# A trunk of pooling mixer, attention and two gated convolutional feed-forward blocks

A Trainium2 kernel in Tile, and a series of changes to it. Each change is traced through the code, then its result is given.

The work is a list of units: each unit with a source takes a block of weight rows, which a `nc.sync` DMA loads into a `raw` tile and which is split into high and low `F32R` parts before TensorE multiplies it into PSUM banks of the eight-slot tag `ps`. A row group handled with seven products (`mk_seven(kind, j)`) takes two units, the second of kind "b", and the last unit of a group is followed by its `post`, which evacuates the banks with ScalarE and VectorE, at once or through `later`. `later(n, fn)` defers vector work, block transposes and attention outputs until n further units have been issued, so an entry that falls due in a unit runs ahead of the `post` of that unit. Under `tc.manual_schedule()` the order of the code is the order on each engine. The semaphores for tile dependencies and slot reuse are generated, and many tags have a single slot, so a tile can wait for the last reader of the one before it.

## The inputs

The reference program's inputs, by name, type and shape:

~~~text
x: float32 [1, 256, 2048]
pool_w_in: float32 [1, 2048, 2048]
pool_w_grp: float32 [1, 4, 512, 512]
pool_scale: float32 [1, 2048]
pool_w_out: float32 [1, 2048, 2048]
attn_w_q: float32 [1, 2048, 2048]
attn_w_o: float32 [1, 2048, 2048]
shared_w_k: float32 [2048, 2048]
shared_w_v: float32 [2048, 2048]
ffn_w_up: float32 [2, 2048, 11008]
ffn_conv_w: float32 [2, 3, 11008]
ffn_conv_b: float32 [2, 11008]
ffn_w_down: float32 [2, 5504, 2048]
ln1_g: float32 [2, 2048]
ln1_b: float32 [2, 2048]
ln2_g: float32 [2, 2048]
ln2_b: float32 [2, 2048]
~~~

## The kernel

This version passes the check below. Parts that the changes do not touch are left out, as marked.

~~~python
import math
from contextlib import ExitStack
import concourse.bass as bass
import concourse.tile as tile
from concourse import mybir
from concourse._compat import with_exitstack
from concourse.masks import make_identity
F32 = mybir.dt.float32
F32R = mybir.dt.float32r
I32 = mybir.dt.int32
AF = mybir.ActivationFunctionType
OP = mybir.AluOpType
AX = mybir.AxisListType
D = 2048
T = 256
P = 128
NQ = 4
FF = 5504
NF = FF // P
ALPHA = 4.0 ** 0.25
EPS = 1e-5
SP_AHEAD = 3
WARM = 5
WARM2 = 2
LD_AHEAD = 5
NEG = -1e30
@with_exitstack
def trunk(ctx: ExitStack, tc: tile.TileContext, x, pool_w_in, pool_w_grp, pool_scale, pool_w_out,
# ... lines 29 to 31 left out
    V, A, PE = nc.vector, nc.scalar, nc.tensor
    ctx.enter_context(tc.manual_schedule())
    const = ctx.enter_context(tc.tile_pool(name="const", bufs=1))
    rawp = ctx.enter_context(tc.tile_pool(name="rawp", bufs=3))
    wp = ctx.enter_context(tc.tile_pool(name="wp", bufs=SP_AHEAD + 1))
    xcp = ctx.enter_context(tc.tile_pool(name="xcp", bufs=7))
    hp = ctx.enter_context(tc.tile_pool(name="hp", bufs=5))
    lnp = ctx.enter_context(tc.tile_pool(name="lnp", bufs=1))
    psp = ctx.enter_context(tc.tile_pool(name="psp", bufs=8, space=bass.MemoryType.PSUM))
    def bank(nm):
        return psp.tile([P, 512], F32, name=nm, tag="ps")
# ... lines 43 to 46 left out
    def pieces(i, nk):
        return [slice(k, k + 1) for k in range(nk)] if i < 4 else [slice(0, nk)]
    def do_load(i, part=None):
        src = units[i][0]
        if src is None:
            return
        nk, n = src.shape[0] // P, src.shape[1]
        if not part:
            raw[i] = rawp.tile([P, nk, n], F32, name=f"raw{i}", tag="raw")
        rows = src.rearrange("(k p) n -> p k n", p=P)
        ks = pieces(i, nk)
        for s in ks if part is None else ks[1:] if part else ks[:1]:
            nc.sync.dma_start(raw[i][:, s], rows[:, s])
    def do_split(i):
# ... lines 61 to 64 left out
        wh[i] = wp.tile(shape, F32R, name=f"wh{i}", tag="wh")
        wl[i] = wp.tile(shape, F32R, name=f"wl{i}", tag="wl")
# ... lines 67 to 72 left out
    def split_sums(i, kind):
        h = wh[i] = wp.tile([P, 4, 512], F32R, name=f"wh{i}", tag="wh")
        l = wl[i] = wp.tile([P, 4, 512], F32R, name=f"wl{i}", tag="wl")
# ... lines 76 to 92 left out
    def ahead(i):
        while state["loaded"] < min(len(units), i + LD_AHEAD + 1):
            do_load(state["loaded"])
            state["loaded"] += 1
        n = max(0, min(i - 1, SP_AHEAD) if i > 2 else 0)
        while state["split"] < min(len(units), i + n + 1):
            do_split(state["split"])
            state["split"] += 1
    def later(n, fn):
        if n == 0:
            fn()
        else:
            pending.append([n, fn])
# ... lines 106 to 123 left out
    XW = T + 2
# ... lines 125 to 150 left out
    def group(w, r0s, c0, ncol, xqs, post, mode="ab", mids=(), shifted=False):
        ps = []
        for j, (r0, nr) in enumerate(r0s):
            last = j == len(r0s) - 1
            units.append((w[r0:r0 + nr, c0:c0 + ncol],
                          mm_quad(xqs[j], ps, j == 0, last, mode, mids[j] if j < len(mids) else None, shifted),
                          (lambda: post(ps)) if last else None))
    def group_tm(w, r0s, c0, ncol, xqs, post, apart=False, seven=(), early=None):
        ps, held = [], []
        def leave():
            early(*ps[2:4])
        def opened():
            ps.extend([bank("t0"), bank("t1")])
            if seven:
                ps.extend([bank("s2"), bank("s3")])
        opening, closing = (min(seven), max(seven)) if seven else (None, None)
        def mk_seven(kind, j):
# ... lines 168 to 172 left out
                def a(k, t):
                    return lambda hl, kk: x[:, k + kk, hl, t * P:t * P + P]
                def sm(i):
                    return lambda hl, kk: sums[i][hl][:, kk, :]
# ... lines 177 to 189 left out
            return go
        def go_t(h, l, q, t, j, to=None, c=slice(0, 512)):
            nk = h.shape[1]
            s = slice(t * P, t * P + P)
            to = ps[t] if to is None else to
            for k in range(nk):
                xh, xl = q[:, k, 0, s], q[:, k, 1, s]
                PE.matmul(to, xh, h[:, k, c], start=j == 0 and k == 0, stop=False)
                PE.matmul(to, xh, l[:, k, c], start=False, stop=False)
                PE.matmul(to, xl, h[:, k, c], start=False, stop=j == len(r0s) - 1 and k == nk - 1)
# ... lines 200 to 219 left out
        def done():
            if not apart:
                post(0, ps[0])
                if len(seven) < len(r0s):
                    post(1, ps[1])
                else:
                    post(1, ps[1], 0)
                for y, z in ST.pop("onto", ()):
                    nc.gpsimd.dma_start(y, z, accum_op=OP.add)
# ... lines 229 to 236 left out
    def quad_tile(nm):
        return xcp.tile([P, 4, 2, XW], F32R, name=nm, tag="xc")
    def lo_part(dst, src, n):
        V.tensor_tensor(dst[:, 0:n, 1, :T], src, dst[:, 0:n, 0, :T].bitcast(F32), OP.subtract)
    def split_act(dst, src):
        n = src.shape[1]
        A.copy(dst[:, 0:n, 0, :T], src)
        lo_part(dst, src, n)
    rows4 = [(512 * j, 512) for j in range(4)]
    pools = {}
    H, XC, XP, ST = {}, {}, {}, {}
    vec, cvec, gbx = [], [], {}
    ident = const.tile([P, P], F32, name="ident")
    onesd = const.tile([P, P], F32, name="onesd")
    neg1 = const.tile([P, P], F32R, name="neg1")
    ones4 = const.tile([P, P], F32R, name="ones4")
    epst = const.tile([P, 1], F32, name="epst")
    inv = const.tile([P, 1, 16], F32, name="inv")
    cnt = const.tile([P, 3, P], F32, name="cnt")
    negm = const.tile([P, 3, P], F32, name="negm")
    xsrcs = [lambda j=j: XC[j] for j in range(4)]
    psrcs = [lambda j=j: XP[j] for j in range(4)]
    def resid_last(c, first, lay, which, after):
        def post(ps):
            for m in range(4):
# ... lines 262 to 282 left out
    def square(q, m):
        if m == 0:
            ST["sq"] = lnp.tile([P, 4, T], F32, name="sq", tag="sq")
        A.activation(ST["sq"][:, m:m + 2], H[q][:, m:m + 2], AF.Square)
    def fold(src, acc, nm, dt=F32):
        t2 = lnp.tile([P, 2, T], F32, name="fold2", tag="fold2")
        V.tensor_tensor(t2, src[:, 0:2, :], src[:, 2:4, :], OP.add)
        t1 = lnp.tile([P, T], dt, name=nm, tag=nm if acc is None and dt == F32 else "f1")
        V.tensor_tensor(t1, t2[:, 0, :], t2[:, 1, :], OP.add)
        if acc is None:
            return t1
        V.tensor_tensor(acc, acc, t1, OP.add)
        return acc
    def folds(q):
        ST["S"] = fold(H[q], ST["S"], "S")
        ST["Q"] = fold(ST["sq"], ST["Q"], "Q")
    def stats(q):
        square(q, 0)
        square(q, 2)
        folds(q)
    def shift(s, first, lay, which):
        ps = bank("shift")
        PE.matmul(ps[:, :T], ones4, s, start=True, stop=True)
        cs = lnp.tile([P, T], F32R, name="cs", tag="cs")
# ... lines 307 to 310 left out
        def one():
            V.tensor_tensor(H[0], H[0], cb, OP.subtract)
            if first:
                pre(1)
            stats(0)
        def two():
            xp(0, lay, which)
            if first:
                pre(2)
                pre(3)
        def pre(q):
            V.scalar_tensor_tensor(H[q], H[q], ALPHA, cb, op0=OP.mult, op1=OP.subtract)
        later(1, one)
        later(2, two)
    def xp(q, lay, which):
        g0 = 32 * which
        XP[q] = t = quad_tile("xp")
        for m in range(4):
            g = vec[lay][:, g0 + 4 * q + m:g0 + 4 * q + m + 1]
            A.activation(t[:, m, 0, :T], H[q][:, m, :], AF.Copy, scale=g)
            V.scalar_tensor_tensor(t[:, m, 1, :T], H[q][:, m, :], g, t[:, m, 0, :T].bitcast(F32),
                                   op0=OP.mult, op1=OP.subtract)
        A.copy(t[:, :, :, T:], gbx[lay, which][:, 4 * q:4 * q + 4].bitcast(F32))
    def chain(ps, lay, which, after):
        PE.matmul(ps[:, :T], onesd, ST["S"], start=True, stop=True)
        PE.matmul(ps[:, T:], onesd, ST["Q"], start=True, stop=True)
        rm = lnp.tile([P, 4, T], F32, name="rm", tag="sq")
# ... lines 338 to 346 left out
        def norm(q):
            V.tensor_tensor(H[q], H[q], rb, OP.mult)
            V.tensor_tensor(H[q], H[q], mb, OP.subtract)
        def affine(q):
            XC[q] = quad_tile("xc")
            for m in range(4):
                j = 4 * q + m
                A.activation(H[q][:, m, :], H[q][:, m, :], AF.Identity,
                             scale=vec[lay][:, g0 + j:g0 + j + 1], bias=vec[lay][:, g0 + 16 + j:g0 + 17 + j])
            A.copy(XC[q][:, :, 0, :T], H[q])
        def lo(q):
            lo_part(XC[q], H[q], 4)
            if after is not None:
                later((8, 11, 14, 17)[q], lambda: after(q))
# ... lines 361 to 368 left out
    def norm_evac(ps, nb, dst):
        wgb = lnp.tile([P, 4, 2], F32, name="wgb", tag="wgb", bufs=2)
        for m in range(nb):
            A.copy(wgb[:, m, :], ps[m][:, T:XW])
        for m0 in range(0, nb, 2):
            ts = [(m, dst(m)) for m in range(m0, min(nb, m0 + 2))]
            for m, t in ts:
                V.tensor_tensor(t, ps[m][:, :T], ST["rs"], OP.mult)
            for m, t in ts:
                V.scalar_tensor_tensor(t, ST["mr"], wgb[:, m, 0:1], t, op0=OP.mult, op1=OP.subtract)
                A.activation(t, t, AF.Identity, scale=-1.0, bias=wgb[:, m, 1:2])
    def turns(mark, n, nb):
        a, b = units[mark:mark + n], units[mark + n:mark + n + nb]
        units[mark:mark + n + nb] = a[:n - 1] + b[:1] + a[n - 1:] + b[1:]
    def add_last(w, rows, srcs, first, lay, which, after=None):
        for c in range(4):
            group(w, rows, 512 * c, 512, srcs, resid_last(c, first, lay, which, after),
                  mode="a" if c == 3 else "ab", shifted=c > 0 and not first)
    PADW = 16
    pooled_q, mixed_q = {}, {}
    def pool_post(g):
        def post(ps):
            pp = pools["pool"]
            w = 2 << g
            p = pools["pb"][g % 2]
            for m in range(4):
                A.copy(p[:, m, PADW:], ps[m][:, :T])
                if g < 3:
                    V.tensor_tensor(p[:, m, PADW:], p[:, m, PADW:], ps[m][:, T:], OP.add)
            cur, lo, sh = p, 0, 1
            while sh < w:
                nxt = pp.tile([P, 4, PADW + T], F32, name="sw", tag="sw", bufs=2)
                V.tensor_tensor(nxt[:, :, lo + sh:], cur[:, :, lo + sh:], cur[:, :, lo:PADW + T - sh], OP.add)
                cur, lo, sh = nxt, lo + sh, 2 * sh
            po = pp.tile([P, 4, PADW + T], F32, name="po", tag="sw", bufs=2)[:, :, :T]
            n = w - 1
            e = pp.tile([P, 4, 16], F32, name="edge", tag="edge", bufs=2)
# ... lines 406 to 409 left out
            def two():
                pooled_q[g] = quad_tile("pooled")
                split_act(pooled_q[g], po)
            later(1, two)
        return post
    def grp_post(g):
        def post(ps):
            mixed_q[g] = t = quad_tile("mixed")
            for m in range(4):
                sc = vec[0][:, 64 + 4 * g + m:65 + 4 * g + m]
                A.activation(t[:, m, 0, :T], ps[m][:, :T], AF.Copy, scale=sc)
                V.scalar_tensor_tensor(t[:, m, 1, :T], ps[m][:, :T], sc, t[:, m, 0, :T].bitcast(F32),
                                       op0=OP.mult, op1=OP.subtract)
        return post
    XIN = {}
    def x_quad(q, halves=(0, 1)):
        xin = XIN
        if halves[0] == 0:
            H[q] = hp.tile([P, 4, T], F32, name="h", tag="h")
            XC[q] = quad_tile("xc")
        for half in halves:
            ps = bank("xT")
            for kk in range(2):
                for t in range(2):
                    k = 2 * half + kk
                    PE.transpose(ps[:, kk * T + t * P:kk * T + t * P + P], xin[q, t][:, k * P:(k + 1) * P], ident)
            pv2 = ps.rearrange("p (k t) -> p k t", k=2)
            s = slice(2 * half, 2 * half + 2)
            A.copy(XC[q][:, s, 0, :T], pv2)
            V.tensor_tensor(XC[q][:, s, 1, :T], pv2, XC[q][:, s, 0, :T].bitcast(F32), OP.subtract)
            before.setdefault(min(q + 1, 3), []).append(lambda s=s, pv2=pv2: A.copy(H[q][:, s, :], pv2))
    def add_in(g, mids=()):
        group(pool_w_in[0], rows4, 512 * g, 512, xsrcs, pool_post(g), mode="a" if g == 3 else "ab", mids=mids)
    def add_grp(g):
        group(pool_w_grp[0, g], [(0, 512)], 0, 512, [lambda: pooled_q[g]], grp_post(g), mode="a")
# ... lines 445 to 451 left out
    add_grp(1)
    mark = len(units)
    add_last(pool_w_out[0], [(512 * j, 512) for j in (3, 2, 1, 0)], [lambda j=j: mixed_q[j] for j in (3, 2, 1, 0)],
             True, 0, 0, after=lambda q: to_tokens(q))
    outs = units[mark:]
    del units[mark:]
    units.extend(outs[:2])
    add_grp(0)
    units.extend([outs[2], outs[4], outs[3]] + outs[5:])
    marks.append(len(units))
    def ffn(lay):
        w_up, w_dn = ffn_w_up[lay], ffn_w_down[lay]
        gq, gates, xs = {}, {}, {}
        chunks = [(0, 3), (3, 6), (6, 8), (8, 11)]
        every = (0, 1, 2, 3)
        sevens = {q: every for q in range(8)}
        sevens[0] = sevens[3] = (2, 3)
        sets = {0: "C", 1: "A", 2: "B", 3: "C", 4: "A", 5: "B", 6: "A", 7: "CB"[lay], 9: "A"}
        if lay == 1:
            sevens[9] = (0, 2)
        else:
            sevens[7] = (0, 1)
        free, done, own_at = {}, {}, {}
        def pads():
            u = pools["ffn"].tile([P, 4, 2 + T], F32, name="u", tag="t4")
            V.memset(u[:, :, 0:2], 0.0)
            return u
        def evac(ps, nb, mode):
            u = pads()
            if mode == "x":
                norm_evac(ps, nb, lambda m: u[:, m, 2:])
                return u
            for m in range(nb):
                A.copy(u[:, m, 2:], ps[m][:, T:])
                V.tensor_tensor(u[:, m, 2:], u[:, m, 2:], ps[m][:, :T], OP.add)
            return u
        def conv(u, blk0, nb, then, quick=False):
            cv = cvec[lay]
            c = pools["ffn"].tile([P, 4, T], F32, name="c", tag="t4")
            for m in range(nb):
                j = blk0 + m
                A.activation(c[:, m, :], u[:, m, 2:], AF.Identity, scale=cv[:, 2, j:j + 1], bias=cv[:, 3, j:j + 1])
            def tap(i, to):
                for m in range(nb):
                    j = blk0 + m
                    A.activation(to[:, m, :], u[:, m, i:i + T], AF.Copy, scale=cv[:, i, j:j + 1])
                V.tensor_tensor(c[:, :nb], c[:, :nb], to[:, :nb], OP.add)
            def second():
                tap(1, pools["ffn"].tile([P, 4, T], F32, name="a", tag="t4"))
            def third():
                tap(0, u[:, :, 0:T])
                then(c)
            for n, fn in ((1, second), (2, third)):
                later(0 if quick else n, fn)
        def gate_post(q, nb, mode):
            def post(ps):
                later(2 if mode == "x" else 0, lambda: gate_chain(q, nb, mode, ps))
            return post
        def gate_chain(q, nb, mode, ps):
                u = evac(ps, nb, mode)
                def gated(c):
                    def three():
                        A.activation(c[:, :nb], c[:, :nb], AF.Silu)
                        gates[q] = c
                    later(1, three)
                later(1, lambda: conv(u, 4 * q, nb, gated))
        def left_sums(q, s):
            where = sets[q]
            fp = pools["ffn"]
            pool, tag = {"A": (lnp, "sq"), "B": (hp, "h"), "C": (fp, "xsc")}[where]
            two = pool.tile([P, 2, 2, 2, P], F32R, name="xs01", tag=tag, bufs=1 if where == "C" else None)
            def apart():
                return [lnp.tile([P, 2, P], F32R, name=f"xs3{nm}", tag=nm) for nm in ("S", "Q")]
            if where == "B":
                one = apart()
            else:
                one = fp.tile([P, 2, 2, P], F32R, name="xs2", tag="xs" if where == "A" else "xsd", bufs=1)
                one = [one[:, 0], one[:, 1]]
            if len(sevens[q]) < 4 and q not in own_at:
                own = apart()
            else:
                own = [gq[q][:, 0:2, hl, P:T] for hl in range(2)]
            xs[q] = [[two[:, i, hl] for hl in range(2)] for i in range(2)] + [one, own]
            a11, a12, a21, a22 = (s[:, k:k + 2, t * P:t * P + P] for k, t in ((0, 0), (2, 0), (0, 1), (2, 1)))
            f = pools["ffn"].tile([P, 4, 2 + T], F32, name="f", tag="t4")[:, :, :T]
            d = [f[:, i].rearrange("p (k t) -> p k t", k=2) for i in range(4)]
            V.tensor_tensor(d[0], a21, a22, OP.add)
            V.tensor_tensor(d[1], d[0], a11, OP.subtract)
            V.tensor_tensor(d[2], a21, a11, OP.subtract)
            if q not in own_at:
                V.tensor_tensor(d[3], a12, d[1], OP.subtract)
            def rest():
                both = f[:, 0:2].rearrange("p s (k t) -> p s k t", k=2)
                halve([((two[:, :, 0], two[:, :, 1]), both), (one, d[2])] + [(own, d[3])] * (q not in own_at))
            def halve(vs):
                for v, src in vs:
                    A.copy(v[0], src)
                for v, src in vs:
                    V.tensor_tensor(v[1], src, v[0].bitcast(F32), OP.subtract)
            def last():
                f = pools["ffn"].tile([P, 4, 2 + T], F32, name="f", tag="t4")[:, :, :T]
                d = [f[:, i].rearrange("p (k t) -> p k t", k=2) for i in range(2)]
                for hl in range(2):
                    V.tensor_tensor(d[hl], gq[q][:, 2:4, hl, :P].bitcast(F32), two[:, 1, hl].bitcast(F32), OP.subtract)
                V.tensor_tensor(d[0], d[0], d[1], OP.add)
                halve([(own, d[0])])
            later(1, rest)
            if q in own_at:
                at(own_at[q], last)
        def val_post(q, nb, mode):
            def post(ps):
                later(1 if q == 0 else 0, lambda: val_chain(q, nb, mode, ps))
            return post
        def val_chain(q, nb, mode, ps):
            u = evac(ps, nb, mode)
            def valued(c):
                s = gates.pop(q)
                V.tensor_tensor(s[:, :nb], s[:, :nb], c[:, :nb], OP.mult)
                def three():
                    gq[q] = quad_tile("g")
                    split_act(gq[q], s[:, :nb])
                    if q in sevens:
                        left_sums(q, s)
                at(free.get(q, 0), three)
            after(done.get(q, 0) or state["done"] + (0 if q in (2, 5) or (q == 10 and lay == 0) else 1), lambda: conv(u, NF + 4 * q, nb, valued, q == 10))
        def after(u, fn):
            later(max(u - state["done"], 0), fn)
        def at(u, fn):
            later(max(u - state["done"], 1), fn)
        def up(q):
            nb = min(4, NF - 4 * q)
            x0 = q == 0
            mode = "x" if x0 else "ab"
            mark = len(units)
            group(w_up, rows4, 512 * q, nb * P, psrcs if x0 else xsrcs, gate_post(q, nb, mode),
                  mode=mode)
            group(w_up, rows4, FF + 512 * q, nb * P, xsrcs, val_post(q, nb, "ab"))
            us = units[mark:]
            del units[mark:]
            return us[:4], us[4:]
        def weave(us, ks):
            items = []
            for k in ks:
                if len(k) > 3 and k[3] == "b":
                    items[-1].append(k)
                else:
                    items.append([k])
            ends = []
            def put(item):
                units.extend(item)
                ends.append(len(units) - 1)
            for i, u in enumerate(us):
                if len(items) == 2 and i % 2 == 0:
                    put(items[i // 2])
                units.append(u)
                if len(items) > 2 and i > 0:
                    put(items[i - 1])
            return ends
        def down(n, last):
            qs = (7, 6) if n == 2 and lay == 0 else range(*chunks[n])
            rows = [(512 * q, min(512, FF - 512 * q)) for q in qs]
            srcs = [lambda q=q: gq[q] for q in qs]
            groups = []
            mark = len(units)
            for c in range(4):
                sv = {j: (lambda q=q: xs[q]) for j, q in enumerate(qs) if c in sevens.get(q, ())}
                group_tm(w_dn, rows, 512 * c, 512, srcs, tm_post(lay, n, c), apart=last and c == 3,
                         seven=sv, early=early_post(c, not last))
                groups.append(units[mark:])
                del units[mark:]
            return groups
        for q in range(3):
# ... lines 624 to 649 left out
    HT = {}
    def to_tokens(q):
        if q == 0:
            ST["hb"] = hp.tile([P, 4, T], F32, name="hb", tag="h")
        hb = ST["hb"]
        hf = hb.rearrange("p m t -> p (m t)")
        V.transpose(hf.rearrange("p (t m c) -> p m t c", t=2, m=4), H[q].rearrange("p m (t c) -> p m t c", t=2))
        def to():
            HT[q] = hp.tile([P, 4, T], F32, name="ht", tag="h").rearrange("p a t -> p (a t)").rearrange(
                "p (t c) -> p t c", t=2)
            return HT[q].rearrange("p t c -> p (t c)")
        moves(hf, to)
    def moves(fr, to):
        fr = fr.rearrange("p (k b j) -> p b k j", k=8, b=4)
        dst = []
        def part(i, n):
            if i == 0:
                dst.append(to().rearrange("p (k a j) -> p a k j", k=8, a=4))
            for ab in range(i, i + n):
                a, b = ab // 4, ab % 4
                nc.sync.dma_start(dst[0][32 * b:32 * b + 32, a], fr[32 * a:32 * a + 32, b])
        for k, (i, n) in enumerate(((0, 6), (6, 5), (11, 5))):
            later(k + 1, lambda i=i, n=n: part(i, n))
    def to_features(c):
        hb = hp.tile([P, 4, T], F32, name="hb", tag="h")
        hf = hb.rearrange("p m t -> p (m t)")
        V.transpose(hf.rearrange("p (m t c) -> p t m c", m=4, t=2), HT[c].rearrange("p t (m c) -> p t m c", m=4))
        def to():
            H[c] = hp.tile([P, 4, T], F32, name="h", tag="h")
            return H[c].rearrange("p m t -> p (m t)")
        moves(hf, to)
    def early_post(c, by_dma):
        def post(p16, p75):
            w = lnp.tile([P, 512], F32, name="w", tag="fold2")
            u = lnp.tile([P, 256], F32, name="u3", tag="f1")
# ... lines 685 to 689 left out
            if by_dma:
                u5 = lnp.tile([P, 256], F32, name="u5", tag="cs")
# ... lines 692 to 701 left out
    def tm_post(lay, n, c):
        parts = [slice(0, 256), slice(256, 512)]
        first, last = n == 0, n == 3
        def post(t, ps, half=None):
            y = HT[c][:, t, :]
            if lay == 0 and n == 2 and t == 1:
                later(3, lambda: to_features(c))
            if half is None and first:
# ... lines 710 to 715 left out
            else:
                V.tensor_tensor(y[:, parts[half]], y[:, parts[half]], ps[:, :256], OP.add)
            if not last:
                return
            if c == 0 and t == 0:
                ST["bn"] = lnp.tile([P, 2, 8, 6], F32, name="bn", tag="cs")
            for i in range(2) if half is None else (half,):
                V.bn_stats(ST["bn"][:, t, 2 * c + i, :], y[:, parts[i]])
            if c == 2 and t == 1:
                for nm, w in (("g", ln2_g), ("b", ln2_b)):
                    r = rawp.tile([P, 4, 512], F32, name=nm, tag="raw")
                    nc.sync.dma_start(r.rearrange("p a c -> p (a c)"), w[1:2, :].to_broadcast([P, D]))
                    ST[nm] = r
                later(2, early)
            if c == 3 and t == 0:
                finish0()
            if c == 3 and half == 1:
                finish1()
        def store(by, cc, t, c=slice(0, 512)):
            by.dma_start(out[0, t * P:(t + 1) * P, 512 * cc:512 * cc + 512][:, c], HT[cc][:, t, c])
        def early():
            for t in range(2):
                for cc in range(3):
                    z = HT[cc][:, t, :]
                    V.tensor_tensor(z, z, ST["g"][:, cc, :], OP.mult)
        def finish0():
            mv = lnp.tile([P, 6], F32, name="mv", tag="mv", bufs=2)
# ... lines 743 to 749 left out
            w = lnp.tile([P, 2, 512], F32, name="w", tag="sq")
            for cc in range(2):
                A.activation(z[cc], z[cc], AF.Copy, scale=mv[:, 3:4])
                V.scalar_tensor_tensor(w[:, cc, :], g[cc], mv[:, 4:5], b[cc], op0=OP.mult, op1=OP.add)
                nc.gpsimd.dma_start(z[cc], w[:, cc, :], accum_op=OP.add)
            V.scalar_tensor_tensor(z[3], z[3], mv[:, 3:4], b[3], op0=OP.mult, op1=OP.add)
            store(nc.sync, 3, 0)
            t = lnp.tile([P, 512], F32, name="w2", tag="fold2")
            V.scalar_tensor_tensor(t, g[2], mv[:, 4:5], b[2], op0=OP.mult, op1=OP.add)
            V.scalar_tensor_tensor(z[2], z[2], mv[:, 3:4], t, op0=OP.mult, op1=OP.add)
            for cc in (2, 0, 1):
                store(nc.sync, cc, 0)
        def finish1():
            mv = lnp.tile([P, 6], F32, name="mv", tag="mv", bufs=2)
            V.bn_aggr(mv[:, 0:2], ST["bn"][:, 1])
            z = [HT[cc][:, 1, :] for cc in range(4)]
            g, b = [ST["g"][:, cc, :] for cc in range(4)], [ST["b"][:, cc, :] for cc in range(4)]
            ps = [bank("gb") for cc in range(3)]
            for cc in range(3):
                PE.matmul(ps[cc], ident, b[cc], start=True, stop=False)
            A.activation(mv[:, 2:3], mv[:, 1:2], AF.Sqrt, bias=epst)
            V.reciprocal(mv[:, 3:4], mv[:, 2:3])
            V.scalar_tensor_tensor(mv[:, 4:5], mv[:, 0:1], -1.0, mv[:, 3:4], op0=OP.mult, op1=OP.mult)
            dg = lnp.tile([P, P], F32, name="dg", tag="f1")
            V.tensor_scalar(dg, ident, mv[:, 4:5], None, op0=OP.mult)
            for cc in range(3):
                PE.matmul(ps[cc], dg, g[cc], start=False, stop=True)
            V.scalar_tensor_tensor(z[3], z[3], mv[:, 0:1], g[3], op0=OP.subtract, op1=OP.mult)
            V.scalar_tensor_tensor(z[3], z[3], mv[:, 3:4], b[3], op0=OP.mult, op1=OP.add)
            store(nc.scalar, 3, 1)
            for cc in range(2):
                V.scalar_tensor_tensor(z[cc], z[cc], mv[:, 3:4], ps[cc], op0=OP.mult, op1=OP.add)
                store((nc.sync, nc.scalar)[cc], cc, 1)
            for by, c in zip((nc.sync, nc.scalar), parts):
                V.scalar_tensor_tensor(z[2][:, c], z[2][:, c], mv[:, 3:4], ps[2][:, c], op0=OP.mult, op1=OP.add)
                store(by, 2, 1, c)
        return post
    ffn(0)
    marks.append(len(units))
    scale = 1.0 / math.sqrt(P)
    qk, pr, oq, pT, vts = {}, {}, {}, {}, {}
    def v_tile(c):
        if c not in vts:
            vts[c] = pools["attn"].tile([P, 2, 512], F32, name="vt", tag="vt")
        return vts[c][:, 0, :], vts[c][:, 1, :]
    def v_post(c):
        def post(t, ps):
            v = v_tile(c)[t]
            if c > 0:
                V.tensor_tensor(v, v, ps, OP.add)
            elif t == 0:
                A.copy(v, ps)
            else:
                V.tensor_copy(v, ps)
            if t == 1 and c == 3:
                later(1, lambda: transposes(c, (0, 1)))
                later(2, lambda: transposes(c, (2, 3)))
                later(2, lambda: outputs(c, (0, 1)))
                later(3, lambda: outputs(c, (2, 3)))
        return post
    def v_early(c):
        def early(p16, p75):
            v0, v1 = v_tile(c)
            left, right = v0[:, :256], v0[:, 256:]
            A.copy(left, p16[:, :256])
            V.tensor_tensor(right, left, p16[:, 256:], OP.add)
            V.tensor_tensor(v1[:, :256], right, p75[:, :256], OP.add)
            V.tensor_tensor(right, right, p75[:, 256:], OP.add)
            V.tensor_tensor(v1[:, 256:], v1[:, :256], p75[:, 256:], OP.add)
        return early
    vsums = {}
    def v_sums(q, then):
        ap = pools["attn"]
        x = H[q]
        a11, a12, a21, a22 = (x[:, k:k + 2, t * P:t * P + P] for k, t in ((0, 0), (2, 0), (0, 1), (2, 1)))
        f = ap.tile([P, 4, T], F32, name="f", tag="k")
        d = [f[:, i].rearrange("p (k t) -> p k t", k=2) for i in range(4)]
        V.tensor_tensor(d[0], a21, a22, OP.add)
        V.tensor_tensor(d[1], d[0], a11, OP.subtract)
        V.tensor_tensor(d[2], a21, a11, OP.subtract)
        V.tensor_tensor(d[3], a12, d[1], OP.subtract)
        def rest():
            if q < 3:
                t = quad_tile("xsum")
                vsums[q] = [[t[:, i, hl, :T].rearrange("p (k t) -> p k t", k=2) for hl in range(2)] for i in range(4)]
                split_act(t, f)
                then()
                return
            w = lnp.tile([P, 2, T], F32R, name="vs0", tag="fold2")
            z = ap.tile([P, 2, T], F32R, name="vs3", tag="vs3")
            vs = [[w[:, 0], w[:, 1]], [z[:, 0], z[:, 1]]]
            for pair in (("S", "Q"), ("cs", "f1")):
                vs.append([lnp.tile([P, T], F32R, name=f"vs{nm}", tag=nm) for nm in pair])
            for i, v in enumerate(vs):
                A.copy(v[0], f[:, i])
            for i, v in enumerate(vs):
                V.tensor_tensor(v[1], f[:, i], v[0].bitcast(F32), OP.subtract)
            vsums[q] = [[u.rearrange("p (k t) -> p k t", k=2) for u in v] for v in vs]
            then()
        later(1, rest)
    def qk_post(nm, hq):
        def post(ps):
            later(2 if hq == 0 and nm == "k" else 0, lambda: evac(ps))
        def evac(ps):
            ap = pools["attn"]
            o = ap.tile([P, 4, T], F32, name=nm, tag=nm)
            qk[nm] = o
            if hq == 0 and nm == "k":
                norm_evac(ps, 4, lambda m: o[:, m, :])
            else:
                for m in range(4):
                    A.copy(o[:, m, :], ps[m][:, T:])
                    V.tensor_tensor(o[:, m, :], o[:, m, :], ps[m][:, :T], OP.add)
            if nm == "q":
                later(2, lambda: scores(hq, range(0, 2)))
                if hq < 3:
                    later(4 - (hq == 1), lambda: blocks(hq, (0, 1)))
                    later(7 - (hq == 1), lambda: blocks(hq, (2, 3)))
                    later(10 if hq == 1 else 8, lambda: outputs(hq, (0, 1)))
                    later(11, lambda: outputs(hq, (2, 3)))
                later(3, lambda: scores(hq, range(2, 4)))
                if hq == 0:
                    later(4, lambda: v_sums(3, lambda: v_sums(1, lambda: v_sums(2, lambda: None))))
        return post
    def scores(hq, ms):
        ap = pools["attn"]
        for m in ms:
            ps = bank("s")
            q, k = qk["q"][:, m, :], qk["k"][:, m, :]
            PE.matmul(ps[:, 0:P], q[:, :P], k[:, :P], start=True, stop=True)
            PE.matmul(ps[:, P:3 * P], q[:, P:], k, start=True, stop=True)
            if m % 2 == 0:
                two = ap.tile([P, 2, 3, P], F32, name="p", tag="p", bufs=2)
            s = two[:, m % 2]
            sf, nf, cf = (t.rearrange("p a b -> p (a b)") for t in (s, negm, cnt))
            V.scalar_tensor_tensor(sf, ps[:, :3 * P], scale, nf, op0=OP.mult, op1=OP.add)
            mx = ap.tile([P, 6], F32, name="mx", tag="mx", bufs=4)
            parts = ((0, slice(0, P)), (1, slice(P, 3 * P)))
            for t, sl in parts:
                V.tensor_reduce(mx[:, t:t + 1], sf[:, sl], AX.X, OP.max)
            V.tensor_scalar(mx[:, 2:4], mx[:, 0:2], -1.0, None, op0=OP.mult)
            for t, sl in parts:
                A.activation(sf[:, sl], sf[:, sl], AF.Exp, bias=mx[:, 2 + t:3 + t])
            pr[hq, m] = (s, mx, two)
        for m in ms:
            s, mx, _ = pr[hq, m]
            sf, cf = (t.rearrange("p a b -> p (a b)") for t in (s, cnt))
            for t, sl in parts:
                V.scalar_tensor_tensor(sf[:, sl], sf[:, sl], 1.0, cf[:, sl], op0=OP.mult, op1=OP.mult,
                                       accum_out=mx[:, 4 + t:5 + t])
            V.reciprocal(mx[:, 0:2], mx[:, 4:6])
            for t, sl in parts:
                V.tensor_scalar(sf[:, sl], sf[:, sl], mx[:, t:t + 1], None, op0=OP.mult)
    def turned(hq, ms):
        pool, tag = (pools["attn"], "pT") if ms[0] == 0 else (lnp, "sq")
        t = pool.tile([P, 2, 3 * P], F32, name="pTs", tag=tag)
        for m in ms:
            pT[hq, m] = t[:, m % 2]
        return t
    def transposes(hq, ms):
        t = turned(hq, ms)
        for m in ms:
            ps = bank("pT")
            s = pr.pop((hq, m))[0]
            for i in range(3):
                PE.transpose(ps[:, i * P:(i + 1) * P], s[:, i, :], ident)
            A.copy(t[:, m % 2], ps[:, :3 * P])
    def blocks(hq, ms):
        two = pr.pop((hq, ms[0]))[2]
        pr.pop((hq, ms[1]))
        b = hp.tile([P, 6 * P], F32, name="pb", tag="h")
        V.transpose(b, two.rearrange("p h s k -> p (h s k)"))
        t = turned(hq, ms)
        to = t.rearrange("p h s -> p (h s)").rearrange("p (k a j) -> p a k j", k=6, a=4)
        fr = b.rearrange("p (k b j) -> p b k j", k=6, b=4)
        def move(rows):
            for i in rows:
                for j in range(4):
                    nc.sync.dma_start(to[32 * j:32 * j + 32, i], fr[32 * i:32 * i + 32, j])
        later(1, lambda: move((0, 1)))
        later(2, lambda: move((2, 3)))
    def outputs(hq, ms):
        if ms[0] == 0:
            oq[hq] = quad_tile("o")
        vt = vts[hq]
        for m in ms:
            hd = slice(m * P, (m + 1) * P)
            ps = bank("o")
            t = pT.pop((hq, m))
            PE.matmul(ps[:, :T], vt[:, 0, hd], t[:, :T], start=True, stop=False)
            PE.matmul(ps[:, P:T], vt[:, 1, hd], t[:, T:], start=False, stop=True)
            A.copy(oq[hq][:, m, 0, :T], ps[:, :T])
            V.tensor_tensor(oq[hq][:, m, 1, :T], ps[:, :T], oq[hq][:, m, 0, :T].bitcast(F32), OP.subtract)
    def v_group(hq):
        js = (0, 1, 2, 3)
        seven = {0: (), 1: (1, 2, 3), 2: (1, 2, 3), 3: (3,)}[hq]
        group_tm(shared_w_v, rows4, 512 * hq, 512, xsrcs, v_post(hq),
                 seven={j: (lambda j=j: vsums[j]) for j in js if j in seven}, early=v_early(hq))
    for hq in range(4):
        x0 = hq == 0
        group(shared_w_k, rows4, 512 * hq, 512, psrcs if x0 else xsrcs, qk_post("k", hq), mode="x" if x0 else "ab")
        if hq in (1, 2):
            v_group(hq)
        group(attn_w_q[0], rows4, 512 * hq, 512, xsrcs, qk_post("q", hq))
        if hq in (0, 3):
            v_group(hq)
    add_last(attn_w_o[0], rows4, [lambda j=j: oq[j] for j in range(4)], True, 1, 0, after=to_tokens)
    marks.append(len(units))
    ffn(1)
    marks.append(len(units))
    with tc.tile_pool(name="start", bufs=1) as stp:
        one1 = stp.tile([P, P], F32, name="one1")
        for q in range(NQ):
            for t in range(2):
                XIN[q, t] = stp.tile([P, 512], F32, name=f"xin{q}{t}")
            halves = [slice(0, 256), slice(256, 512)] if q == 0 else [slice(0, 512)]
            for i, h in enumerate(halves):
                for t in range(2):
                    nc.sync.dma_start(XIN[q, t][:, h], x[0, t * P:(t + 1) * P, 512 * q:512 * q + 512][:, h])
                if q == 0:
                    do_load(0, i)
# ... lines 971 to 974 left out
            if q == 0:
                make_identity(nc, ident)
                V.memset(one1, 1.0)
                warm = bank("warm")
                for i in range(WARM):
                    PE.matmul(warm[:, :P], one1, one1, start=True, stop=True)
        V.memset(onesd, 1.0 / D)
        V.memset(neg1.bitcast(F32), 0.0)
# ... lines 983 to 985 left out
        for c in range(16):
            nc.gpsimd.memset(inv[:, :, c:c + 1], 1.0 / (c + 1))
        x_quad(0, (0,))
        warm = bank("warm")
        for i in range(WARM2):
            PE.matmul(warm[:, :P], one1, one1, start=True, stop=True)
        run_units(3)
    with tc.tile_pool(name="pool", bufs=1) as pp:
        pools["pool"] = pp
        pools["pb"] = [pp.tile([P, 4, PADW + T], F32, name=f"pb{i}") for i in range(2)]
        for b in pools["pb"]:
            V.memset(b[:, :, :PADW], 0.0)
        vrow, crow = [], []
        for l in range(2):
            n = 80 if l == 0 else 64
            r = pp.tile([80, P], F32, name=f"vrow{l}")
            for j, w in enumerate((ln1_g, ln1_b, ln2_g, ln2_b)):
                nc.gpsimd.dma_start(r[16 * j:16 * j + 16], w[l].rearrange("(k p) -> k p", p=P))
            if l == 0:
                nc.gpsimd.dma_start(r[64:80], pool_scale[0].rearrange("(k p) -> k p", p=P))
            vrow.append((r, n))
            cr = pp.tile([2 * NF, 4, P], F32, name=f"crow{l}")
            nc.gpsimd.dma_start(cr[:, 0:3, :], ffn_conv_w[l].rearrange("j (k p) -> k j p", p=P))
            nc.gpsimd.dma_start(cr[:, 3, :], ffn_conv_b[l].rearrange("(k p) -> k p", p=P))
            crow.append(cr)
        def late_consts(l):
            r, n = vrow[l]
            ps = bank("vT")
            PE.transpose(ps[:, :n], r[:n], ident[:n, :n])
            t = const.tile([P, 80], F32, name=f"vec{l}")
            A.copy(t[:, :n], ps[:, :n])
            vec.append(t)
            for which in ((0, 1) if l == 0 else (0,)):
                gx = const.tile([P, 16, 2, 2], F32R, name=f"gb{l}{which}")
                gb = t[:, 32 * which:32 * which + 32].rearrange("p (s k) -> p k s", s=2)
                A.copy(gx[:, :, 0, :], gb)
                V.tensor_tensor(gx[:, :, 1, :], gb, gx[:, :, 0, :].bitcast(F32), OP.subtract)
                gbx[l, which] = gx
            ps = bank("cT")
            for j in range(4):
                PE.transpose(ps[:, 128 * j:128 * j + 2 * NF], crow[l][:, j, :], ident[:2 * NF, :2 * NF])
            t = const.tile([P, 4, 2 * NF], F32, name=f"cv{l}")
            A.copy(t, ps.rearrange("p (j c) -> p j c", j=4)[:, :, :2 * NF])
            cvec.append(t)
        def masks(i):
            both = lnp.tile([P, 4, T], F32, name="dist", tag="sq")
            dist, fm = (both[:, j, :P] for j in range(2))
            two = lnp.tile([P, 2, T], I32, name="idist", tag="fold2")
            idist, im = two[:, 0, :P], two[:, 1, :P]
            nc.gpsimd.iota(dist, pattern=[[-1, P]], base=P * (i == 1), channel_multiplier=1,
                           allow_small_or_imprecise_dtypes=True)
            cn = cnt[:, i, :]
# ... lines 1038 to 1045 left out
            if i == 0:
                for t in (cnt, negm):
                    A.copy(t[:, 2, :], t[:, 0, :])
        for i in range(2):
            later(9 + i, lambda i=i: masks(i))
# ... lines 1051 to 1053 left out
    with tc.tile_pool(name="ffn0", bufs=4) as fp:
        pools["ffn"] = fp
        run_units(marks[1])
    with tc.tile_pool(name="attn", bufs=1) as ap:
        pools["attn"] = ap
        run_units(marks[2])
    with tc.tile_pool(name="ffn1", bufs=4) as fp:
        pools["ffn"] = fp
        run_units(marks[3])
_INS = ["x", "pool_w_in", "pool_w_grp", "pool_scale", "pool_w_out", "attn_w_q", "attn_w_o", "shared_w_k",
        "shared_w_v", "ffn_w_up", "ffn_conv_w", "ffn_conv_b", "ffn_w_down", "ln1_g", "ln1_b", "ln2_g", "ln2_b"]
_OUTS = [((1, 256, 2048), "float32")]
def kernel(**inputs):
# ... lines 1067 to 1073 left out
    for name in _INS:
        a = _np.ascontiguousarray(inputs[name])
        arrays[f"in_{name}_dram"] = a
        args.append(nc.dram_tensor(f"in_{name}_dram", a.shape, _mybir.dt.from_np(a.dtype), kind="ExternalInput").ap())
    for i, (shape, dtype) in enumerate(_OUTS):
        dt = _mybir.dt.from_np(_np.dtype(dtype))
        args.append(nc.dram_tensor(f"out_{i}_dram", shape, dt, kind="ExternalOutput").ap())
# ... lines 1081 to 1086 left out
~~~

## The check

Each version is built for the chip and then run in the instruction-level simulator with its race detector on. The run must end, and the outputs must be finite and agree with the reference within bounds. A version can fail by a data race (a PSUM bank conflict among them), a semaphore race, a deadlock, NaN or inf, wrong values, a read of memory that it has not written, or a refusal by the build. The simulator fills memory that was never written with NaN and refuses most reads of bytes that still belong to an earlier tile. Tile gives a tile its slot at its first write; tiles of one tag take their slots in the order in which the code first writes them, while other ready work may be reordered; a deadlock over slots is found when the kernel is built.

## Change 1, to the kernel above

This one passes the check and is taken as given; some later changes start from it.

~~~diff
--- before.py
+++ after.py
@@ -948,10 +948,10 @@
     for hq in range(4):
         x0 = hq == 0
         group(shared_w_k, rows4, 512 * hq, 512, psrcs if x0 else xsrcs, qk_post("k", hq), mode="x" if x0 else "ab")
-        if hq in (1, 2):
+        if hq == 1:
             v_group(hq)
         group(attn_w_q[0], rows4, 512 * hq, 512, xsrcs, qk_post("q", hq))
-        if hq in (0, 3):
+        if hq != 1:
             v_group(hq)
     add_last(attn_w_o[0], rows4, [lambda j=j: oq[j] for j in range(4)], True, 1, 0, after=to_tokens)
     marks.append(len(units))
~~~

## Change 2, to the kernel above

~~~diff
--- before.py
+++ after.py
@@ -862,12 +862,12 @@
                     V.tensor_tensor(o[:, m, :], o[:, m, :], ps[m][:, :T], OP.add)
             if nm == "q":
                 later(2, lambda: scores(hq, range(0, 2)))
+                later(3, lambda: scores(hq, range(2, 4)))
                 if hq < 3:
-                    later(4 - (hq == 1), lambda: blocks(hq, (0, 1)))
-                    later(7 - (hq == 1), lambda: blocks(hq, (2, 3)))
-                    later(10 if hq == 1 else 8, lambda: outputs(hq, (0, 1)))
-                    later(11, lambda: outputs(hq, (2, 3)))
-                later(3, lambda: scores(hq, range(2, 4)))
+                    later(4, lambda: blocks(hq, (0, 1)))
+                    later(7, lambda: blocks(hq, (2, 3)))
+                    later(11 if hq == 1 else 8, lambda: outputs(hq, (0, 1)))
+                    later(12 if hq == 1 else 11, lambda: outputs(hq, (2, 3)))
                 if hq == 0:
                     later(4, lambda: v_sums(3, lambda: v_sums(1, lambda: v_sums(2, lambda: None))))
         return post
~~~

The change queues the second `scores` call before the `blocks` calls, and for `hq == 1` runs `blocks` and `outputs` one unit later. Two things are to be checked: whether `outputs(1, (2, 3))` reads `vts[1]` before `v_group(2)` needs the single `vt` slot for `vts[2]`, and whether each `pTs` tile of `hq == 1` is read before `blocks(2, ...)` needs its slot.

Let unit 0 be the last unit of `attn_w_q` for `hq == 1`. `shared_w_k` for `hq == 2` takes units 1 to 4, and `v_group(2)` takes 5 to 11: row group 0 once, the three in `seven` twice. `attn_w_q` begins at 12. `outputs(1, (2, 3))` is due at 12, after that unit has opened the four banks that `evac` will read. In unit 11 `v_early(2)` and `v_post(2)` were to move `t0`, `t1`, `s2`, `s3` into `vts[2]`, whose one `vt` slot `vts[1]` still holds.

So `ps` has 4 + 4 = 8 slots taken, and `bank("o")` asks for a ninth. Four return when `vts[2]` is written, which waits for `vts[1]`, whose last readers are the matmuls into that `o` bank and the one after it. The other four return after unit 15, whose matmuls stand behind the `o` matmuls. The Trainium skill's page "PSUM — Partial Sum Buffer" has matmuls start in program order.

The `pTs` slots are no obstacle, since `blocks(2, (0, 1))` is due only at 19. The build stops on the circle `vts[1]`, `o`, `ps`, `vts[2]`.

Verdict: it deadlocks.

Result: the version deadlocked.

~~~text
DeadlockException: Deadlock detected!
Tile vt_10889 (needed by I-10890, InstTensorCopy from kernel.py::814) is waiting for a slot of tag 'vt' (without tag= or offset=, a tile's tag is its name) of pool 'attn' (bufs=1); all of that tag's slots are held by vt_10229.
Tile o_10939 (needed by I-10940, InstMatmult from kernel.py::939) is waiting for a slot of tag 'ps' of pool 'psp' (bufs=8); all of that tag's slots are held by acc_10903, acc_10904, acc_10905, acc_10906, s2_10648, s3_10649, t0_10646, t1_10647.
Tile raw238_10949 (needed by I-10950, InstDMACopy from kernel.py::59) is waiting for a slot of tag 'raw' of pool 'rawp' (bufs=3); all of that tag's slots are held by raw235_10824, raw236_10848, raw237_10897.
If the tiles on a line above must be live at the same time, raise bufs= for their tag or give some of them another tag.
[cut]
~~~

## Change 3, on top of change 1

~~~diff
--- before.py
+++ after.py
@@ -801,11 +801,6 @@
                 A.copy(v, ps)
             else:
                 V.tensor_copy(v, ps)
-            if t == 1 and c == 3:
-                later(1, lambda: transposes(c, (0, 1)))
-                later(2, lambda: transposes(c, (2, 3)))
-                later(2, lambda: outputs(c, (0, 1)))
-                later(3, lambda: outputs(c, (2, 3)))
         return post
     def v_early(c):
         def early(p16, p75):
@@ -861,13 +856,13 @@
                     A.copy(o[:, m, :], ps[m][:, T:])
                     V.tensor_tensor(o[:, m, :], o[:, m, :], ps[m][:, :T], OP.add)
             if nm == "q":
-                later(2, lambda: scores(hq, range(0, 2)))
-                if hq < 3:
-                    later(4 - (hq == 1), lambda: blocks(hq, (0, 1)))
-                    later(7 - (hq == 1), lambda: blocks(hq, (2, 3)))
-                    later(10 if hq == 1 else 8, lambda: outputs(hq, (0, 1)))
-                    later(11, lambda: outputs(hq, (2, 3)))
-                later(3, lambda: scores(hq, range(2, 4)))
+                s0, b0, b1, o0, o1 = ((2, 4, 7, 8, 11), (2, 4, 7, 12, 14), (9, 11, 14, 15, 18), (2, 3, 5, 7, 8))[hq]
+                later(s0, lambda: scores(hq, range(0, 2)))
+                later(b0, lambda: blocks(hq, (0, 1)))
+                later(s0 + 1, lambda: scores(hq, range(2, 4)))
+                later(b1, lambda: blocks(hq, (2, 3)))
+                later(o0, lambda: outputs(hq, (0, 1)))
+                later(o1, lambda: outputs(hq, (2, 3)))
                 if hq == 0:
                     later(4, lambda: v_sums(3, lambda: v_sums(1, lambda: v_sums(2, lambda: None))))
         return post
~~~

The change sends `hq == 3` through `blocks` instead of `transposes` and takes the delays of `scores`, `blocks` and `outputs` from a table per `hq`. Two things are to be checked: whether `scores(2, ...)` still finds its own head group's keys in `qk["k"]`, and whether `outputs(1, ...)` reads `vts[1]` before `v_group(2)` needs the `vt` slot.

From the end of `attn_w_q` for `hq == 2`, `v_group(2)` takes units 1 to 7, with row group 0 once and the three in `seven` twice. `shared_w_k` for `hq == 3` takes 8 to 11. The table puts `scores(2, ...)` at 9 and 10. `qk["k"]` is replaced in `evac` after unit 11, so both calls read head group 2's keys, and the `k` slot is rewritten only after those reads.

From the end of `attn_w_q` for `hq == 1`, `v_group(2)` takes 9 to 15 and first writes `vts[2]` in 15. `outputs(1, ...)` reads `vts[1]` at 12 and 14, so the `vt` slot is free by then. At 12 quad 1's sums have had their last read in 11. Four `XC` tiles, `oq[0]` and quad 2's sums leave the seventh `xc` slot to `oq[1]`.

For `hq == 3`, `blocks` at 3 and 5 issue their moves by 5 and 7, and `outputs` follow at 7 and 8. `v_group(3)` ends at 5, and `add_last` reads `oq[3]` first in unit 9.

Verdict: it passes the check.

Result: the version passed the check.

## Change 4, on top of change 3

~~~diff
--- before.py
+++ after.py
@@ -466,7 +466,7 @@
         every = (0, 1, 2, 3)
         sevens = {q: every for q in range(8)}
         sevens[0] = sevens[3] = (2, 3)
-        sets = {0: "C", 1: "A", 2: "B", 3: "C", 4: "A", 5: "B", 6: "A", 7: "CB"[lay], 9: "A"}
+        sets = {0: "C", 1: "A", 2: "B", 3: "C", 4: "A", 5: "B", 6: "A", 7: "B", 9: "A"}
         if lay == 1:
             sevens[9] = (0, 2)
         else:
@@ -895,34 +895,23 @@
             V.reciprocal(mx[:, 0:2], mx[:, 4:6])
             for t, sl in parts:
                 V.tensor_scalar(sf[:, sl], sf[:, sl], mx[:, t:t + 1], None, op0=OP.mult)
-    def turned(hq, ms):
-        pool, tag = (pools["attn"], "pT") if ms[0] == 0 else (lnp, "sq")
-        t = pool.tile([P, 2, 3 * P], F32, name="pTs", tag=tag)
-        for m in ms:
-            pT[hq, m] = t[:, m % 2]
-        return t
-    def transposes(hq, ms):
-        t = turned(hq, ms)
-        for m in ms:
-            ps = bank("pT")
-            s = pr.pop((hq, m))[0]
-            for i in range(3):
-                PE.transpose(ps[:, i * P:(i + 1) * P], s[:, i, :], ident)
-            A.copy(t[:, m % 2], ps[:, :3 * P])
     def blocks(hq, ms):
         two = pr.pop((hq, ms[0]))[2]
         pr.pop((hq, ms[1]))
         b = hp.tile([P, 6 * P], F32, name="pb", tag="h")
         V.transpose(b, two.rearrange("p h s k -> p (h s k)"))
-        t = turned(hq, ms)
+        pool, tag = (pools["attn"], "pT") if ms[0] == 0 else (lnp, "sq")
+        t = pool.tile([P, 2, 3 * P], F32, name="pTs", tag=tag)
+        for m in ms:
+            pT[hq, m] = t[:, m % 2]
         to = t.rearrange("p h s -> p (h s)").rearrange("p (k a j) -> p a k j", k=6, a=4)
         fr = b.rearrange("p (k b j) -> p b k j", k=6, b=4)
-        def move(rows):
-            for i in rows:
+        def move():
+            for i in range(4):
                 for j in range(4):
-                    nc.sync.dma_start(to[32 * j:32 * j + 32, i], fr[32 * i:32 * i + 32, j])
-        later(1, lambda: move((0, 1)))
-        later(2, lambda: move((2, 3)))
+                    by = nc.sync if i < 2 else nc.gpsimd
+                    by.dma_start(to[32 * j:32 * j + 32, i], fr[32 * i:32 * i + 32, j])
+        later(1, move)
     def outputs(hq, ms):
         if ms[0] == 0:
             oq[hq] = quad_tile("o")
~~~

The change gives `q == 7` set `"B"` in both layers, removes `turned` and `transposes`, and issues all moves of a block together on two DMA queues. Two things are to be checked: whether every `S` and `Q` tile that `left_sums(7, s)` makes in layer 0 can get its slot, and whether `pTs` is fully written before `outputs` reads it.

In layer 0 `sevens[7]` is `(0, 1)`, and `sets[7]` is now `"B"`. For `where == "B"`, `left_sums` sets `one = apart()`, which makes an `S` and a `Q` tile in `lnp`, where each of these two tags has one slot. Columns 2 and 3 come after the seven-product columns and still read all of `gq[7]`, so `own` cannot overlay it and 7 cannot be in `own_at`: `len(sevens[q]) < 4` holds and `own = apart()` makes a second `S` and a second `Q`. All four stand in `xs[7]`.

`rest` calls `halve`, whose first loop runs `A.copy(v[0], src)` for `two`, `one`, `own` in turn. The copy for `one` takes the `S` slot, and the copy for `own` needs it again. The first `S` is released by the matmuls of `down` for column 1. Column 0 comes before them and reads `own`, whose copy is waiting. One slot, two tiles live at once: the circle is closed.

The merged `move` is sound: it is issued one unit after `blocks`, and the table leaves at least three units from `blocks` to `outputs`. Layer 0 comes before attention, and the build stops there.

Verdict: it deadlocks.

Result: the version deadlocked.

~~~text
DeadlockException: Deadlock detected!
Tile xs3S_7015 (needed by I-7062, InstTensorCopy from kernel.py::548) is waiting for a slot of tag 'S' of pool 'lnp' (bufs=1); all of that tag's slots are held by xs3S_7013.
Tile raw156_7213 (needed by I-7214, InstDMACopy from kernel.py::59) is waiting for a slot of tag 'raw' of pool 'rawp' (bufs=3); all of that tag's slots are held by raw151_6971, raw152_7022, raw154_7121.
If the tiles on a line above must be live at the same time, raise bufs= for their tag or give some of them another tag.
  line 1065, in kernel: with _tile.TileContext(nc) as tc:
~~~

## Change 5, to the kernel above

~~~diff
--- before.py
+++ after.py
@@ -862,12 +862,12 @@
                     V.tensor_tensor(o[:, m, :], o[:, m, :], ps[m][:, :T], OP.add)
             if nm == "q":
                 later(2, lambda: scores(hq, range(0, 2)))
+                later(3, lambda: scores(hq, range(2, 4)))
                 if hq < 3:
-                    later(4 - (hq == 1), lambda: blocks(hq, (0, 1)))
-                    later(7 - (hq == 1), lambda: blocks(hq, (2, 3)))
-                    later(10 if hq == 1 else 8, lambda: outputs(hq, (0, 1)))
-                    later(11, lambda: outputs(hq, (2, 3)))
-                later(3, lambda: scores(hq, range(2, 4)))
+                    later(4, lambda: blocks(hq, (0, 1)))
+                    later(7, lambda: blocks(hq, (2, 3)))
+                    later(12 if hq == 1 else 8, lambda: outputs(hq, (0, 1)))
+                    later(13 if hq == 1 else 11, lambda: outputs(hq, (2, 3)))
                 if hq == 0:
                     later(4, lambda: v_sums(3, lambda: v_sums(1, lambda: v_sums(2, lambda: None))))
         return post
~~~

The change queues the second `scores` call before `blocks`, and for `hq == 1` delays `blocks` by one unit and both `outputs` calls by two. Two things are to be checked: whether both `outputs(1, ...)` calls read `vts[1]` before `v_group(2)` needs the `vt` slot, and whether `bank("o")` can get a `ps` slot beside the banks of open groups.

Take the last unit of `attn_w_q` for `hq == 1` as 0. Four units of `shared_w_k` follow, then `v_group(2)` in units 5 to 11, because row groups 1, 2 and 3 are in `seven` and take two units each. Both `outputs(1, ...)` calls, due at 12 and 13, are the last readers of `vts[1]`. `v_early(2)` writes `vts[2]` at the end of unit 11, and `vt` has one slot in `attn`. The write waits for readers that the code places after it.

At that point `t0`, `t1`, `s2`, `s3` of `v_group(2)` cannot be evacuated: 4 of 8 `ps` slots. Unit 12 opens the four banks of `attn_w_q` for `hq == 2`: 8 of 8. Then `outputs(1, (0, 1))` asks for `bank("o")`. The first four slots wait for `vts[2]`, that tile for `vts[1]`, and that for the matmuls into `o`. The last four wait for units 13 to 15, which come behind the `o` matmul on TensorE, whose matmuls keep program order by the Trainium skill's "PSUM — Partial Sum Buffer". No slot can come free, and the build deadlocks.

Verdict: it deadlocks.

Result: the version deadlocked.

~~~text
DeadlockException: Deadlock detected!
Tile o_10929 (needed by I-10930, InstMatmult from kernel.py::939) is waiting for a slot of tag 'ps' of pool 'psp' (bufs=8); all of that tag's slots are held by acc_10892, acc_10893, acc_10894, acc_10895, s2_10648, s3_10649, t0_10646, t1_10647.
Tile vt_10878 (needed by I-10879, InstTensorCopy from kernel.py::814) is waiting for a slot of tag 'vt' (without tag= or offset=, a tile's tag is its name) of pool 'attn' (bufs=1); all of that tag's slots are held by vt_10229.
Tile raw238_10939 (needed by I-10940, InstDMACopy from kernel.py::59) is waiting for a slot of tag 'raw' of pool 'rawp' (bufs=3); all of that tag's slots are held by raw235_10824, raw236_10848, raw237_10886.
If the tiles on a line above must be live at the same time, raise bufs= for their tag or give some of them another tag.
[cut]
~~~

## Change 6, to the kernel above

~~~diff
--- before.py
+++ after.py
@@ -466,11 +466,11 @@
         every = (0, 1, 2, 3)
         sevens = {q: every for q in range(8)}
         sevens[0] = sevens[3] = (2, 3)
-        sets = {0: "C", 1: "A", 2: "B", 3: "C", 4: "A", 5: "B", 6: "A", 7: "CB"[lay], 9: "A"}
+        sets = {0: "C", 1: "A", 2: "B", 3: "C", 4: "A", 5: "B", 6: "A", 7: "B", 9: "A"}
         if lay == 1:
             sevens[9] = (0, 2)
         else:
-            sevens[7] = (0, 1)
+            del sevens[7]
         free, done, own_at = {}, {}, {}
         def pads():
             u = pools["ffn"].tile([P, 4, 2 + T], F32, name="u", tag="t4")
@@ -527,7 +527,7 @@
             else:
                 one = fp.tile([P, 2, 2, P], F32R, name="xs2", tag="xs" if where == "A" else "xsd", bufs=1)
                 one = [one[:, 0], one[:, 1]]
-            if len(sevens[q]) < 4 and q not in own_at:
+            if q == 9:
                 own = apart()
             else:
                 own = [gq[q][:, 0:2, hl, P:T] for hl in range(2)]
@@ -862,12 +862,12 @@
                     V.tensor_tensor(o[:, m, :], o[:, m, :], ps[m][:, :T], OP.add)
             if nm == "q":
                 later(2, lambda: scores(hq, range(0, 2)))
+                later(3, lambda: scores(hq, range(2, 4)))
                 if hq < 3:
-                    later(4 - (hq == 1), lambda: blocks(hq, (0, 1)))
-                    later(7 - (hq == 1), lambda: blocks(hq, (2, 3)))
-                    later(10 if hq == 1 else 8, lambda: outputs(hq, (0, 1)))
+                    later(4, lambda: blocks(hq, (0, 1)))
+                    later(7, lambda: blocks(hq, (2, 3)))
+                    later(8, lambda: outputs(hq, (0, 1)))
                     later(11, lambda: outputs(hq, (2, 3)))
-                later(3, lambda: scores(hq, range(2, 4)))
                 if hq == 0:
                     later(4, lambda: v_sums(3, lambda: v_sums(1, lambda: v_sums(2, lambda: None))))
         return post
@@ -919,15 +919,18 @@
         pr.pop((hq, ms[1]))
         b = hp.tile([P, 6 * P], F32, name="pb", tag="h")
         V.transpose(b, two.rearrange("p h s k -> p (h s k)"))
-        t = turned(hq, ms)
+        pool, tag = (pools["attn"], "pT") if ms[0] == 0 else (lnp, "sq")
+        t = pool.tile([P, 2, 3 * P], F32, name="pTs", tag=tag)
+        for m in ms:
+            pT[hq, m] = t[:, m % 2]
         to = t.rearrange("p h s -> p (h s)").rearrange("p (k a j) -> p a k j", k=6, a=4)
         fr = b.rearrange("p (k b j) -> p b k j", k=6, b=4)
-        def move(rows):
-            for i in rows:
+        def move():
+            for i in range(4):
                 for j in range(4):
-                    nc.sync.dma_start(to[32 * j:32 * j + 32, i], fr[32 * i:32 * i + 32, j])
-        later(1, lambda: move((0, 1)))
-        later(2, lambda: move((2, 3)))
+                    by = nc.sync if i < 2 else nc.gpsimd
+                    by.dma_start(to[32 * j:32 * j + 32, i], fr[32 * i:32 * i + 32, j])
+        later(1, move)
     def outputs(hq, ms):
         if ms[0] == 0:
             oq[hq] = quad_tile("o")
~~~

The change drops `q == 7` from layer 0's `sevens`, limits the separate `own` to `q == 9`, gives `hq == 1` the common delays, and merges the moves over two DMA queues. Two things are to be checked: whether `oq[1]` gets an `xc` slot when `outputs(1, (0, 1))` first writes it, and whether `own` for `q` 0 and 3 holds the right sums when read.

After the last unit of `attn_w_q` for `hq == 1`, `shared_w_k` takes units 1 to 4 and `v_group(2)` 5 to 11: row group 0 in 5, row group 1 in 6 and 7, row group 2 in 8 and 9. `outputs(1, (0, 1))` is due at 8. Quad 1's sums had their last read in 7, so `xc` holds four `XC` tiles, `oq[0]` and quad 2's sums, and `oq[1]` takes the seventh slot. The merged `move` is issued at 5 and 8, before the `outputs` at 8 and 11 that read its `pTs`. `outputs(1, (2, 3))` has six of eight banks in use with its own two, because `attn_w_q` opens its four only in unit 12.

The partial quads that remain are 0 and 3, and 9 in layer 1. Quads 2 and 5 share the chunks of 0 and 3, are set `"B"`, and hold the single `S` and `Q` slots through `one = apart()`. So `own` of 0 and 3 already lay in `gq` by way of `own_at`, and `last` fills it with a12 minus `d[1]`. The test `q == 9` leaves that branch unchanged.

Verdict: it passes the check.

Result: the version passed the check.

## Change 7, on top of change 1

~~~diff
--- before.py
+++ after.py
@@ -466,11 +466,11 @@
         every = (0, 1, 2, 3)
         sevens = {q: every for q in range(8)}
         sevens[0] = sevens[3] = (2, 3)
-        sets = {0: "C", 1: "A", 2: "B", 3: "C", 4: "A", 5: "B", 6: "A", 7: "CB"[lay], 9: "A"}
+        sets = {0: "C", 1: "A", 2: "B", 3: "C", 4: "A", 5: "B", 6: "A", 7: "B", 9: "A"}
         if lay == 1:
             sevens[9] = (0, 2)
         else:
-            sevens[7] = (0, 1)
+            del sevens[7]
         free, done, own_at = {}, {}, {}
         def pads():
             u = pools["ffn"].tile([P, 4, 2 + T], F32, name="u", tag="t4")
@@ -527,7 +527,7 @@
             else:
                 one = fp.tile([P, 2, 2, P], F32R, name="xs2", tag="xs" if where == "A" else "xsd", bufs=1)
                 one = [one[:, 0], one[:, 1]]
-            if len(sevens[q]) < 4 and q not in own_at:
+            if q == 9:
                 own = apart()
             else:
                 own = [gq[q][:, 0:2, hl, P:T] for hl in range(2)]
@@ -862,12 +862,12 @@
                     V.tensor_tensor(o[:, m, :], o[:, m, :], ps[m][:, :T], OP.add)
             if nm == "q":
                 later(2, lambda: scores(hq, range(0, 2)))
+                later(3, lambda: scores(hq, range(2, 4)))
                 if hq < 3:
-                    later(4 - (hq == 1), lambda: blocks(hq, (0, 1)))
-                    later(7 - (hq == 1), lambda: blocks(hq, (2, 3)))
-                    later(10 if hq == 1 else 8, lambda: outputs(hq, (0, 1)))
+                    later(4, lambda: blocks(hq, (0, 1)))
+                    later(7, lambda: blocks(hq, (2, 3)))
+                    later(8, lambda: outputs(hq, (0, 1)))
                     later(11, lambda: outputs(hq, (2, 3)))
-                later(3, lambda: scores(hq, range(2, 4)))
                 if hq == 0:
                     later(4, lambda: v_sums(3, lambda: v_sums(1, lambda: v_sums(2, lambda: None))))
         return post
~~~

The change drops `q == 7` from layer 0's `sevens`, limits the separate `own` to `q == 9`, and gives `hq == 1` the common delays, so `outputs(1, (0, 1))` runs two units earlier. Two things are to be checked: whether `left_sums` still gives each partial `q` a valid `own`, and whether `oq[1]` can get an `xc` slot before `v_group(2)` has read `vsums`.

The partial quads left are 0 and 3, and 9 in layer 1. Quads 2 and 5, set `"B"` in the same chunks as 0 and 3, hold the single `S` and `Q` slots as `one`. So 0 and 3 already took the `gq` branch through `own_at`, `q == 9` keeps `apart()`, and every `own` is valid.

After `attn_w_q` for `hq == 1`, units 1 to 4 are `shared_w_k`, 5 to 8 `attn_w_q` and 9 to 15 `v_group(2)`. `outputs(1, (0, 1))` is due at 8, ahead of that unit's own `post`. `xc` holds four `XC` tiles, `oq[0]` and the sums of quads 1 and 2: seven of seven. The `A.copy` into `oq[1]` waits for row group 1 of `v_group(2)`.

`evac` for `hq == 2` begins with `A.copy` behind that copy, and ScalarE is a strict FIFO by the Trainium skill's "PSUM — Partial Sum Buffer". Its four banks stay taken. With two `o` banks, `t0` and `t1`, `ps` is at eight, and `s2`, which row group 1 needs, is the ninth. Row group 1 cannot read `vsums`, so the copy never starts.

Verdict: it deadlocks.

Result: the version deadlocked.

~~~text
DeadlockException: Deadlock detected!
Tile o_10737 (needed by I-10741, InstTensorCopy from kernel.py::941) is waiting for a slot of tag 'xc' of pool 'xcp' (bufs=7); all of that tag's slots are held by o_9902, xc_9174, xc_9237, xc_9300, xc_9351, xsum_9807, xsum_9861.
Tile s2_10778 (needed by I-10818, InstMatmult from kernel.py::187) is waiting for a slot of tag 'ps' of pool 'psp' (bufs=8); all of that tag's slots are held by acc_10565, acc_10566, acc_10567, acc_10568, o_10738, o_10743, t0_10776, t1_10777.
Tile raw235_10943 (needed by I-10944, InstDMACopy from kernel.py::59) is waiting for a slot of tag 'raw' of pool 'rawp' (bufs=3); all of that tag's slots are held by raw230_10653, raw232_10765, raw234_10867.
If the tiles on a line above must be live at the same time, raise bufs= for their tag or give some of them another tag.
[cut]
~~~
